# A change to a kernel

A Trainium2 kernel in Tile. Each change is traced through the code before it is run; then its result is given, and at the end why.

## The inputs

From the reference program:

~~~python
D_MODEL = 1024
BATCH = 1
SEQ = 1024
DEPTH = 2
DEC_BATCH = 8
DEC_SEQ = 8
PAST_LEN = 8192
PAGE_SIZE = 128
N_EVEN = (DEPTH + 1) // 2
N_ODD = DEPTH // 2
POOL_WINDOWS = (2, 4, 8, 16)
N_POOL_GROUPS = len(POOL_WINDOWS)
D_POOL = D_MODEL // 2
POOL_GROUP = D_POOL // N_POOL_GROUPS
POOL_BUF = max(POOL_WINDOWS) - 1
D_CONF = D_MODEL // 2
CONF_WIDTH = 31
D_GCONV = D_MODEL
GCONV_WIDTH = 3
D_FF = 2816
FFN_CONV_WIDTH = 3
N_MEM = 256
N_MEM_HEADS = 4
MEM_HEAD_DIM = D_MODEL // N_MEM_HEADS
RMS_EPS = 1e-6
LN_EPS = 1e-5
NORM_MIX_PRE, NORM_MIX_POST, NORM_X_PRE, NORM_X_POST, NORM_FFN_PRE, NORM_FFN_POST, NORM_MEM = range(7)
N_NORMS = 7
kernel_name = 'hybrid_pool_conformer_shortconv_decoder_step'
~~~

The reference program's inputs, by name, type and shape:

~~~text
x_prompt: float32 [1, 1024, 1024]
x_sample: float32 [8, 8, 1024]
state_pool: float32 [1, 8, 15, 512]
state_conf: float32 [1, 8, 30, 512]
state_gconv: float32 [1, 8, 2, 1024]
state_ffn: float32 [2, 8, 2, 2816]
cache_mem_k: float32 [2, 8, 256, 4, 256]
cache_mem_v: float32 [2, 8, 256, 4, 256]
mem_prompt: float32 [1, 256, 1024]
norm_gains: float32 [2, 7, 1024]
w_in_even: float32 [1, 1024, 1536]
w_pool: float32 [1, 4, 128, 128]
pool_scale: float32 [1, 512]
conf_w: float32 [1, 31, 512]
conf_b: float32 [1, 512]
conf_ln_g: float32 [1, 512]
conf_ln_b: float32 [1, 512]
w_out_even: float32 [1, 1024, 1024]
w_in_odd: float32 [1, 1024, 3072]
gconv_w: float32 [1, 3, 1024]
w_out_odd: float32 [1, 1024, 1024]
w_mem_q: float32 [2, 1024, 1024]
w_mem_k: float32 [2, 1024, 1024]
w_mem_v: float32 [2, 1024, 1024]
w_mem_o: float32 [2, 1024, 1024]
w_ffn_gate: float32 [2, 1024, 2816]
w_ffn_up: float32 [2, 1024, 2816]
ffn_conv_w: float32 [2, 3, 2816]
ffn_conv_b: float32 [2, 2816]
w_ffn_down: float32 [2, 2816, 1024]
~~~

## The kernel

This version passes the check below. Parts that the changes do not touch are left out, as marked.

~~~python
import concourse.bass as bass
import concourse.tile as tile
from concourse import mybir
F32 = mybir.dt.float32
F32R = mybir.dt.float32r
I32 = mybir.dt.int32
AF = mybir.ActivationFunctionType
ALU = mybir.AluOpType
AX = mybir.AxisListType
P = 128
D = 1024
KC = 8
NP = 512
NS = 64
# ... lines 15 to 22 left out
NM = 256
# ... lines 24 to 40 left out
class Half:
    def __init__(self, i):
        self.i = i
        self.n = NP if i == 0 else N2
        if i == 0:
            self.banks = [(0, NP)]
        else:
            self.banks = [(0, HB), (HB, HB)]
# ... lines 49 to 58 left out
class Times:
# ... lines 60 to 62 left out
    def __init__(self):
# ... lines 64 to 68 left out
        self.held = {"vector": [], "gpsimd": []}
# ... lines 70 to 89 left out
    def start(self, engine, outs, ins):
# ... lines 91 to 93 left out
        for a in outs:
# ... lines 95 to 98 left out
    def port(self, engine, t, ns):
        for a, b in self.held["gpsimd" if engine == "vector" else "vector"][-100:]:
            if a <= t < b:
                t = b
        self.held[engine].append((t, t + ns))
        return t
    def run(self, engine, ns, outs, ins, port=False):
        t = self.start(engine, outs, ins)
# ... lines 107 to 117 left out
        for a in outs:
            self.note(a, t, engine)
class Engine:
# ... lines 121 to 156 left out
    def __getattr__(self, op):
        f = getattr(self.eng, op)
        def call(*args, **kw):
            aps = [a for a in args if hasattr(a, "tensor")]
            outs = [kw["out"]] if "out" in kw else [aps.pop(0)]
            if "accum_out" in kw:
                outs.append(kw["accum_out"])
# ... lines 164 to 166 left out
            self.times.run(self.name, self.cost(op, outs[0], ins, kw), outs, ins,
# ... lines 168 to 177 left out
        self.name, self.live, self.freed, self.times = name, tk.live, tk.freed, tk.times
        self.live[name] = self.live.get(name, 0) + 1
# ... lines 180 to 189 left out
        self.slots = [None] * 4
# ... lines 191 to 202 left out
        self.slots = [None] * 4
class Ops:
    def __init__(self, tk, n, name, made=KC):
        self.tk, self.n, self.name, self.made, self.started = tk, n, name, made, False
        self.slots = [None] * KC
# ... lines 208 to 211 left out
    def clear(self):
        self.slots = [None] * KC
# ... lines 214 to 222 left out
class Trunk:
    def __init__(self, tc, t, pools):
        self.tc, self.t = tc, t
        self.times = Times()
        self.live, self.freed = {}, []
# ... lines 228 to 231 left out
        self.order, self.raw, self.ready = [], [], []
        self.n_load = self.n_split = self.n_used = 0
# ... lines 234 to 239 left out
    def slack(self, engine, most=None):
        while self.times.free[engine] - self.now > (BACKLOG if most is None else most):
            yield "step"
    def after(self, *aps):
        while self.now < max(self.times.ready(a) for a in aps) + MARGIN:
            yield "step"
    def pipe(self, n, stages, cond=None, src=None):
        done = [0] * len(stages)
        times = [[0.0] * n for _ in stages]
        while done[-1] < n:
# ... lines 250 to 263 left out
                some = True
            yield None if some else "step"
    def s(self, shape, dt, name):
        if self.count() >= NSLOT["s"]:
            raise RuntimeError("slots: %s for %s" % ({k: n for k, n in self.live.items() if n}, name))
        return Slot(self, shape, dt, name)
    def count(self):
        return sum(self.live.values())
    def room(self, n):
        return self.count() + n + max(2, sum(th.reserve + th.keep for th in self.threads)) <= NSLOT["s"]
    def tt(self, n=594, name="t"):
        return self.times.tile(self.T.tile([P, n], F32, tag="t", name=name), "t", NSLOT["t"])
    def bank(self, shape=(P, 512), name="b"):
        return self.times.tile(self.B.tile(list(shape), F32, tag="b", name=name, bufs=BANKS), "b", BANKS)
    def const(self, name, i, n=1):
        off = CONST_COLS[name][0]
        return self.cst[:, off + i:off + i + n]
    def gain(self, l, g, c):
        return self.const("gain", (l * 7 + g) * 8 + c)
    def load_to(self, i):
        while self.n_load < min(i, len(self.order)):
            w = self.times.tile(self.W.tile([P, 1024], F32, tag="w", name="wraw"), "w", NSLOT["w"])
            self.nc.sync.dma_start(w, self.t["w"][_INDEX[self.order[self.n_load]]])
            self.raw.append(w)
            self.n_load += 1
    def split_to(self, i):
        nc = self.nc
        while self.n_split < min(i, len(self.order)):
            self.load_to(self.n_split + 1)
            w = self.raw.pop(0)
            if self.order[self.n_split][0] in WHOLE:
                self.ready.append(w)
                self.n_split += 1
                continue
            hi = self.times.tile(self.W.tile([P, 1024], F32R, tag="w", name="whi"), "w", NSLOT["w"])
            nc.scalar.activation(out=hi, in_=w, func=AF.Copy)
            unit = self.order[self.n_split]
            self.n_split += 1
            if unit in self.kept:
                self.ready.append([hi, unit])
                continue
            lo = self.times.tile(self.W.tile([P, 1024], F32R, tag="w", name="wlo"), "w", NSLOT["w"])
            nc.vector.tensor_tensor(out=lo, in0=w, in1=hi.bitcast(F32), op=ALU.subtract)
            self.ready.append([hi, lo])
# ... lines 308 to 322 stand in the diff
                nc.sync.dma_start(lo.bitcast(F32), self.kept[w[1]])
                w[1] = lo
        return self.ready.pop(0)
    def background(self):
        some = False
        for rank in range(3):
            if rank == 1:
                some = self.background_splits() or some
            for th, gen in [(x, g) for x in self.turn for g in x.bg if self.rank.get(g, 0) == rank]:
                while True:
                    try:
                        r = next(gen)
                    except StopIteration:
                        th.bg.remove(gen)
                        break
                    if r == "step":
                        break
                    some = True
        return some
    def background_splits(self):
        some = False
        free = self.times.free
        while (self.raw and self.n_split < self.n_used + AHEAD[0] and self.times.ready(self.raw[0]) <= self.now
               and max(free["vector"], free["scalar"]) - self.now <= SPLIT_BACKLOG):
            self.split_to(self.n_split + 1)
            some = True
        return some
    def can_run(self, th):
        w = th.want
        if w is None:
            return True
        if w == "bg":
            return not th.bg
        if w[0] == "wait":
            return w[1]()
        if w[0] == "slots":
            return self.count() + w[1] + sum(x.keep for x in self.threads) <= NSLOT["s"]
        raise ValueError(w)
    def schedule(self, script):
        idle = 0
        for i, th in enumerate(script):
            self.turn = sorted(self.threads, key=lambda x: script.index(x, i) if x in script[i:] else len(script))
            phase = th.phase
            while th.phase == phase:
                if self.can_run(th):
                    th.want = next(th.gen)
                    if th.want == "phase":
                        th.want = None
                        th.phase += 1
                    elif th.want == "pe":
                        th.want = None
                    else:
                        continue
                    self.background()
                    idle = 0
                else:
                    idle = 0 if self.background() else idle + 1
                    self.idle(100)
                    if idle > 2000:
                        raise RuntimeError(
                            "stuck: %s, %s" % ([(x.name, x.phase, x.want, len(x.bg)) for x in self.threads],
                                               {k: n for k, n in self.live.items() if n}))
    def mm3(self, out, w, x, start, stop):
        nc = self.nc
        nc.tensor.matmul(out, lhsT=w[0], rhs=x[0], start=start, stop=False)
        nc.tensor.matmul(out, lhsT=w[0], rhs=x[1], start=False, stop=False)
        nc.tensor.matmul(out, lhsT=w[1], rhs=x[0], start=False, stop=stop)
    @staticmethod
    def wk(w, k):
        return w[0][:, k * P:(k + 1) * P], w[1][:, k * P:(k + 1) * P]
    def proj(self, w, xs, H):
        out = []
        for o, n in H.banks:
            b = self.bank()
            for k in range(KC):
                if xs.made <= k:
                    self.wait_made(xs, k)
                x = xs[k]
                self.mm3(b[:, :n], self.wk(w, k), (x[:, 0, o:o + n], x[:, 1, o:o + n]), k == 0, k == KC - 1)
                if k in MID:
# ... lines 403 to 408 stand in the diff
            if xs.made > k:
                return
            self.idle(100)
        raise RuntimeError("stuck at a chunk")
    def started(self, xs):
        if xs.made >= READY and self.count() + KC - xs.made <= NSLOT["s"]:
            xs.started = True
        return xs.started
    def split(self, dst, src):
        nc = self.nc
        nc.scalar.activation(out=dst[:, 0], in_=src, func=AF.Copy)
        nc.vector.tensor_tensor(out=dst[:, 1], in0=src, in1=dst[:, 0].bitcast(F32), op=ALU.subtract)
    def rstd_gen(self, acc, n, out, dim, eps):
        nc = self.nc
        offs = []
        o = 0
        while o < n:
            offs.append((o, min(P, n - o)))
            o += P
        nt = len(offs)
        yield from self.after(acc)
        ps = self.bank(name="psum_s")
        for j, (o, m) in enumerate(offs):
            o = o + m - P
            nc.tensor.matmul(ps[:, j:j + 1], lhsT=acc[:, o:o + P], rhs=self.ones[:, 0:1])
        r = self.rsqrt(ps[:, :nt], nt, dim, eps)
        yield from self.after(r)
        for o, m in self.spans(n):
            pb = self.bank(name="psum_r") if out is not None else self.norm_bank()
            for i in range(o // P, -(-(o + m) // P)):
                w = min(P, o + m - i * P)
                nc.tensor.matmul(pb[:, i * P - o:i * P - o + w], lhsT=r[:, i:i + 1].to_broadcast([P, P]),
                                 rhs=self.ident[:, P - w:], start=True, stop=True)
            if out is not None:
                nc.scalar.activation(out=out[:, o:o + m], in_=pb[:, :m], func=AF.Copy)
        yield
        return (pb if out is None else out)[:, :n]
    def norm_bank(self):
        return self.times.tile(self.B.tile([P, 512], F32, tag="n", name="psum_n"), "n", 1)
    def rs(self, n):
        return self.tt(name="rs") if n > 512 else None
    @staticmethod
    def spans(n):
        return [(o, min(512, n - o)) for o in range(0, n, 512)]
# ... lines 453 to 468 left out
    def square_add(self, acc, src, n, c, before=None):
# ... lines 470 to 478 left out
    def prenorm_gen(self, H, l, g, ops, x, acc=None):
        nc, n = self.nc, H.n
        if acc is None:
            acc = self.tt(name="acc")[:, :n]
            yield from self.pipe(KC, self.squares(acc, x, n), src=lambda c: x[c])
        r = yield from self.rstd_gen(acc, n, self.rs(n), D, RMS_EPS)
        hs = {}
        def gained(c):
# ... lines 487 to 489 left out
            ops[c]
        def high(c):
            nc.scalar.activation(out=ops[c][:, 0], in_=hs[c], func=AF.Copy)
        def low(c):
            nc.vector.tensor_tensor(out=ops[c][:, 1], in0=hs.pop(c), in1=ops[c][:, 0].bitcast(F32), op=ALU.subtract)
            ops.made = c + 1
        yield from self.pipe(KC, [("vector", gained), ("scalar", high), ("vector", low)],
                             lambda: self.room(1) or ops.started and self.count() < NSLOT["s"])
# ... lines 498 to 508 left out
    def postnorm_gen(self, H, l, g, x, y, acc, y_out=None):
# ... lines 510 to 519 left out
                nc.sync.dma_start(y_out[:, c - 1:c + 1, :], x.pair(c // 2))
        stages = [("vector", gained), ("vector", add)]
        acc2 = None
        if y_out is None:
            acc2 = self.tt(name="acc")[:, :n]
            stages += self.squares(acc2, x, n)
        yield from self.pipe(KC, stages)
        y.clear()
        return acc2
    def chain_gen(self, H, l, g, y, acc, l2, g2, ops, src, dst, y_out=None):
        x = Chunks(self, H.n, "x")
        while not self.room(4):
            yield "step"
        self.load_x(x, src)
        acc2 = yield from self.postnorm_gen(H, l, g, x, y, acc, y_out)
        if y_out is None:
            for i in range(4):
                self.nc.sync.dma_start(dst[:, 2 * i:2 * i + 2, :], x.pair(i))
            yield from self.prenorm_gen(H, l2, g2, ops, x, acc2)
        x.clear()
    def load_x(self, x, src):
        for i in range(4):
            self.nc.sync.dma_start(x.pair(i), src[:, 2 * i:2 * i + 2, :])
    def out_proj(self, th, H, name, ops, y, acc):
        nc = self.nc
        added = None
        for c in range(KC):
            w = self.take((name, c))
            banks = self.proj(w, ops, H)
            yc = y[c]
            for b, (o, n) in zip(banks, H.banks):
                nc.scalar.activation(out=yc[:, o:o + n], in_=b[:, :n], func=AF.Copy)
            added = self.square_add(acc[:, :H.n], yc, H.n, c, added)
            yield "pe"
        added()
        ops.clear()
    def even_in(self, th, H, ops, cat):
        nc = self.nc
        us = [None] * 4
        cbs = [self.s([P, 2, H.n], F32, "cb") for _ in range(2)]
        ready = [0] * 4
        L = CW - 1
        th.bg.append(self.conv_gen(H, us, cbs, ready))
        self.rank[th.bg[-1]] = CONV_RANK + H.i
# ... lines 564 to 574 stand in the diff
            u = self.s([P, L + NP + NB * (L + 8) if H.i else L + NP], F32, "u")
            us_ = None
            if H.i == 0:
                nc.gpsimd.memset(u[:, 0:L], 0.0)
            else:
                nc.gpsimd.tensor_copy(out=u[:, 0:L], in_=self.carry_u[:, c, :])
                us_ = u[:, L + NP:].rearrange("p (b t) -> p b t", t=L + 8)
                nc.sync.dma_start(us_[:, :, 0:L], self.t["st_conf"][:, c])
            for bi, bo, n, to, kind in H.pieces:
                dst, like = u[:, L + to:L + to + n], lambda a: a
                if kind == "s":
                    dst, like = us_[:, :, L:], lambda a: a.rearrange("p (b t) -> p b t", t=8)
                nc.vector.tensor_tensor(out=dst, in0=like(b1[bi][:, bo:bo + n]), in1=like(sg[:, to:to + n]),
                                        op=ALU.mult)
            b1 = b2 = None
            if H.i == 0:
                nc.gpsimd.tensor_copy(out=self.carry_u[:, c, :], in_=u[:, NP:NP + L])
            else:
                nc.gpsimd.dma_start(self.t["o_conf_p"][:, c], u[:, NP:NP + L])
                nc.gpsimd.dma_start(self.t["o_conf_s"][:, c], us_[:, :, 8:])
            us[c] = (u, u[:, :L + NP], us_)
            del u
            yield "phase"
        pls = []
        for g in range(4):
            yield ("slots", 1)
            w = self.take(("in_even", g))
            b1 = self.proj(w, ops, H)
            pls.append(self.s([P, 2, H.n], F32R, "pl"))
            self.pool_chunk(th, H, g, b1, pls)
            yield "pe"
        ops.clear()
        yield "phase"
        yield "bg"
        if H.i == 0:
            self.wpool = self.s([P, 2, 4, P], F32R, "wpool")
            self.split(self.wpool.t, self.wp)
        for g in range(4):
            yield ("slots", 1)
            sc = self.const("pool_scale", g)
            x, c = pls[g], cat[g]
            for o, n in H.banks:
                b = self.bank()
                self.mm3(b[:, :n], (self.wpool[:, 0, g, :], self.wpool[:, 1, g, :]),
# ... lines 619 to 626 left out
    def pool_chunk(self, th, H, g, banks, pls):
# ... lines 628 to 630 left out
        bufs = [self.tt(name="sa")[:, :PB + NP]]
# ... lines 632 to 641 left out
        for bi, bo, n, to, kind in H.pieces:
            src = banks[bi][:, bo:bo + n]
# ... lines 644 to 654 left out
        outs = [pd[:, :NP]] if H.i == 0 else [pd[:, :NP], pd[:, NP:N2].rearrange("p (b t) -> p b t", t=8)]
        for (e, bufs), out, n in zip(parts, outs, (PB + NP, PB + 8)):
            src, d, i = e, 1, 0
            while d < w:
# ... lines 659 to 677 left out
    def conv_gen(self, H, us, cbs, ready):
        left, gens = list(CONV_ORDER), []
        while left or gens:
            while left and len(gens) < 2 and us[left[0]] is not None and self.times.ready(us[left[0]][1]) <= self.now:
# ... lines 682 to 688 left out
            for g in list(gens):
                if next(g, "end") == "end":
                    gens.remove(g)
            yield
    def conv_chunk(self, H, c, uv, cb, ready):
        nc = self.nc
        _, u, us_ = uv
# ... lines 696 to 708 left out
    def ln_gen(self, H, cbs, ready, cat):
# ... lines 710 to 712 left out
        while len(seen) < 4:
# ... lines 714 to 724 left out
        for o, m in H.banks:
            b = self.bank(name="mu")
            nc.tensor.matmul(b[:, :m], lhsT=self.ones, rhs=acc[:, o:o + m])
            mus.append(b)
        def centre(c):
            for b, (o, m) in zip(mus, H.banks):
# ... lines 731 to 742 left out
                                    op=ALU.subtract)
        yield from self.pipe(4, [("vector", scale), ("scalar", silu), ("vector", low)], lambda: self.room(1))
        cbs.clear()
    def taps(self, ext, cv, n, ws, bias=None):
        nc = self.nc
        if bias is None:
            nc.scalar.activation(out=cv[:, :n], in_=ext[:, 0:n], func=AF.Copy, scale=ws[0])
        else:
            nc.scalar.activation(out=cv[:, :n], in_=ext[:, 0:n], func=AF.Identity, scale=ws[0], bias=bias)
        for j in (1, 2):
            nc.vector.scalar_tensor_tensor(out=cv[:, :n], in0=ext[:, j:j + n], scalar=ws[j], in1=cv[:, :n],
                                           op0=ALU.mult, op1=ALU.add)
    def ext_prefix(self, H, ext, carry, c, st):
        nc = self.nc
        if H.i == 0:
            nc.gpsimd.memset(ext[:, 0:2], 0.0)
        else:
            nc.gpsimd.tensor_copy(out=ext[:, 0:2], in_=carry[:, c, :])
            nc.gpsimd.tensor_copy(out=ext[:, 514:594].rearrange("p (b t) -> p b t", t=10)[:, :, 0:2],
                                  in_=st[:, c, :].rearrange("p (b t) -> p b t", t=2))
    def ext_states(self, H, ext, carry, c, outc):
        nc = self.nc
        if H.i == 0:
            nc.gpsimd.tensor_copy(out=carry[:, c, :], in_=ext[:, NP:NP + 2])
        else:
            nc.gpsimd.tensor_copy(out=outc[:, c, 0:2], in_=ext[:, NP:NP + 2])
            nc.gpsimd.tensor_copy(out=outc[:, c, 2:18].rearrange("p (b t) -> p b t", t=2),
                                  in_=ext[:, 514:594].rearrange("p (b t) -> p b t", t=10)[:, :, 8:])
    def ext_views(self, H, ext, sh):
        out = []
        for bi, bo, n, to, kind in H.pieces:
            if kind == "p":
                out.append((bi, slice(bo, bo + n), slice(to, to + n), ext[:, sh + to:sh + to + n], lambda a: a))
            else:
                v = ext[:, 514:594].rearrange("p (b t) -> p b t", t=10)[:, :, sh:sh + 8]
                out.append((bi, slice(bo, bo + n), slice(to, to + n), v,
                            lambda a: a.rearrange("p (b t) -> p b t", t=8)))
        return out
    def odd_in(self, th, H, ops, yv):
        nc = self.nc
        ne = NP if H.i == 0 else 592
        st = outc = None
        if H.i == 1:
            st = self.times.tile(self.T.tile([P, 8, 16], F32, tag="t", name="st_g"), "t", NSLOT["t"])
            nc.sync.dma_start(st, self.t["st_gconv"])
# ... lines 788 to 801 stand in the diff
                nc.vector.tensor_tensor(out=v, in0=like(bc[bi][:, bs]), in1=like(xs[:, ts]), op=ALU.mult)
            self.ext_states(H, ext, self.carry_g, c, outc)
            cv = self.tt(name="cv")
            self.taps(ext, cv, ne, [self.const("gconv_w", c * 3 + j) for j in range(3)])
            yield "pe"
            yield ("slots", 1)
            w = self.take(("in_odd", 8 + c))
            bb = self.proj(w, ops, H)
            z = self.tt(name="z")[:, :H.n]
            for bi, bs, ts, v, like in self.ext_views(H, cv, 0):
                nc.vector.tensor_tensor(out=like(z[:, ts]), in0=like(bb[bi][:, bs]), in1=v, op=ALU.mult)
            self.split(yv[c], z)
            if c == 7:
                ops.clear()
                th.reserve = 0
                if H.i == 1:
                    nc.gpsimd.dma_start(self.t["o_gconv"], outc)
            yield "phase"
    def kv_thread(self, th):
        nc = self.nc
        mem = [self.s([P, 4, NM], F32, "mem") for _ in range(2)]
        for i in range(2):
            nc.sync.dma_start(mem[i].t, self.t["mem"][:, 4 * i:4 * i + 4, :])
            self.load_to(i + 1)
        todo, made, normed = [], [], []
        def chunk(c):
            return mem[c // 4][:, c % 4, :]
        def norm_gen():
            acc = self.tt(name="acc")[:, :NM]
            yield from self.pipe(KC, self.squares(acc, [chunk(c) for c in range(KC)], NM), src=chunk)
            rm = yield from self.rstd_gen(acc, NM, self.tt(name="rm"), D, RMS_EPS)
            def scaled(c):
                nc.vector.tensor_tensor(out=chunk(c), in0=chunk(c), in1=rm, op=ALU.mult)
                normed.append(c)
            yield from self.pipe(KC, [("vector", scaled)])
        def op_gen(l, ops):
            while len(normed) < KC:
                yield "step"
            def gained(c):
                nc.scalar.activation(out=ops[c], in_=chunk(c), func=AF.Copy, scale=self.gain(l, MEM, c))
                made.append(l)
            yield from self.pipe(KC, [("scalar", gained)], src=chunk)
        def out_gen():
            for l in range(2):
                for kind in "kv":
                    for c in range(KC):
                        while not todo:
# ... lines 849 to 866 left out
        for l in range(2):
            yield ("slots", 2)
            mop = [self.s([P, 4, NM], F32, "mop") for _ in range(2)]
            mops[l] = [mop[c // 4][:, c % 4] for c in range(KC)]
# ... lines 871 to 874 left out
            yield ("wait", lambda: l in made)
            for kind in "kv":
                for c in range(KC):
                    yield ("wait", lambda: len(todo) < 4)
                    w = self.take(("%s%d" % (kind, l), c))
                    b = self.bank()
                    for k in range(KC):
                        yield ("wait", lambda: made.count(l) > k)
                        nc.tensor.matmul(b[:, :NM], lhsT=w[:, k * P:(k + 1) * P], rhs=mops[l][k], start=k == 0,
                                         stop=k == KC - 1)
# ... lines 885 to 888 left out
                    if kind == "v" and c == KC - 1:
                        del mop, mops[l]
                    yield "phase" if c % 2 else "pe"
    def turn_v(self, l, h, v):
        nc = self.nc
        b = self.bank((P, 2, DH))
# ... lines 895 to 901 left out
    def load_head(self, l, h, values):
        nc = self.nc
        raw = self.tt(name="kvraw")[:, :2 * NM].rearrange("p (c n) -> p c n", n=NM)
        if values:
            nc.sync.dma_start(raw, self.vd[l][:, :, h * DH:(h + 1) * DH].rearrange("k p d -> p k d"))
        else:
            nc.sync.dma_start(raw, self.kd[l][:, 2 * h:2 * h + 2, :])
        yield from self.after(raw)
        yield from self.free(1)
        o = self.s([P, 2, 2, NM], F32R, "kv")
        self.split(o, raw)
        yield from self.after(o.t)
        return o
    def softmax(self, bank, pr, nt, m=P):
# ... lines 916 to 918 left out
        nc.vector.tensor_reduce(out=mx[:, :nt], in_=bank, axis=AX.X, op=ALU.max, negate=True)
        nc.vector.tensor_scalar(out=mx[:, :nt], in0=mx[:, :nt], scalar1=sc, scalar2=None, op0=ALU.mult)
        sm = self.R.tile([P, 4], F32, tag="sm", name="sm")[:m]
        for j in range(nt):
            nc.scalar.activation(out=pr[:, j, :], in_=bank[:, j, :], func=AF.Exp, scale=sc, bias=mx[:, j:j + 1],
# ... lines 924 to 928 left out
    def free(self, n):
        while self.count() + n > NSLOT["s"]:
            yield "step"
    def scores_gen(self, l, q, done, pr):
        for h in range(NH):
            while done[0] <= h or len(pr) > 1:
                yield "step"
            yield from self.free(4)
            x = [self.s([P, 2, NP], F32R, "qx") for _ in range(2)]
            k = yield from self.load_head(l, h, False)
            yield from self.after(q[2 * h], q[2 * h + 1])
            for dc in range(2):
                yield from self.slack("scalar")
                yield from self.slack("vector")
                self.split(x[dc].t, q[2 * h + dc][:, :NP])
# ... lines 944 to 946 left out
            for half in range(2):
                yield from self.slack("vector")
                yield from self.slack("scalar")
                b = self.bank((P, 2, NM))
                for j in range(2):
                    t0 = (half * 2 + j) * P
                    for dc in range(2):
                        self.mm3(b[:, j, :], (x[dc][:, 0, t0:t0 + P], x[dc][:, 1, t0:t0 + P]),
                                 (k[:, 0, dc, :], k[:, 1, dc, :]), dc == 0, dc == 1)
# ... lines 956 to 959 left out
    def outputs_gen(self, l, pr, o):
        nc = self.nc
        for h in range(NH):
            while h not in pr:
# ... lines 964 to 969 left out
            pts = [self.s([P, 2, NP], F32R, "pt") for _ in range(2)]
            for kc in range(2):
                yield from self.slack("vector")
                b = self.bank()
# ... lines 974 to 976 left out
                yield
            p = pr[h] = None
            del pr[h]
            yield from self.after(pts[0].t, pts[1].t)
            for dc in range(2):
                yield from self.slack("scalar")
                b = self.bank()
                for kc in range(2):
                    self.mm3(b, (v[:, 0, kc, dc * P:(dc + 1) * P], v[:, 1, kc, dc * P:(dc + 1) * P]),
                             (pts[kc][:, 0, :], pts[kc][:, 1, :]), kc == 0, kc == 1)
                nc.scalar.activation(out=o[2 * h + dc][:, :NP], in_=b, func=AF.Copy)
                yield
            v = pts = None
    def attention_gen(self, th, l, H, q, done, out):
        nc = self.nc
        pr = {}
        parts = [[self.scores_gen(l, q, done, pr), self.outputs_gen(l, pr, q)]]
        if H.i:
            smp = Samples(self, l, q)
            parts.append([smp.loader(), smp.scores(), smp.outputs()])
        for gens in parts:
            while gens:
                some = False
                for g in list(gens):
                    try:
                        some = next(g) is None or some
                    except StopIteration:
                        gens.remove(g)
                        some = True
                if not some:
                    yield "step"
                else:
                    yield
        th.keep = 0
        def high(c):
            nc.scalar.activation(out=out[c][:, 0], in_=q[c], func=AF.Copy)
        def low(c):
            nc.vector.tensor_tensor(out=out[c][:, 1], in0=q[c], in1=out[c][:, 0].bitcast(F32), op=ALU.subtract)
        yield from self.pipe(KC, [("scalar", high), ("vector", low)], lambda: self.room(1), src=lambda c: q[c])
    def attend(self, th, H, l, ops, out):
        nc = self.nc
        q, done = Chunks(self, H.n, "q"), [0]
        th.keep = KEEP
        th.bg.append(self.attention_gen(th, l, H, q, done, out))
# ... lines 1021 to 1029 stand in the diff
                    yield "pe"
            done[0] = h + 1
            if h == NH - 1:
                ops.clear()
            yield "phase"
        yield "bg"
    def ffn(self, th, H, l, ops, ys, acc, last=None):
        nc = self.nc
        ne = NP if H.i == 0 else 592
        st = outc = None
        if H.i == 1:
            st = self.times.tile(self.T.tile([P, NF, 16], F32, tag="t", name="st_f"), "t", NSLOT["t"])
            nc.sync.dma_start(st, self.t["st_ffn"][l])
            outc = self.times.tile(self.T.tile([P, NF, 18], F32, tag="t", name="out_f"), "t", NSLOT["t"])
        zs = {}
        def down(f0):
            z = [zs.pop(f0), zs.pop(f0 + 1)]
            if f0 == NF - 2 and last is not None:
                ws = [self.take(("down%d" % l, f0 + i)) for i in range(2)]
                for o, n in H.banks:
                    added = None
                    for c in range(KC):
                        b = self.bank()
                        for i in range(2):
                            self.mm3(b[:, :n], self.wk(ws[c // 4], (c % 4) * 2 + i),
                                     (z[i][:, 0, o:o + n], z[i][:, 1, o:o + n]), i == 0, i == 1)
                        yc = ys[c][:, o:o + n]
                        nc.vector.tensor_tensor(out=yc, in0=yc, in1=b[:, :n], op=ALU.add)
                        added = self.square_add(acc[:, o:o + n], yc, n, c, added)
                        if c % 4 == 3:
                            yield "pe"
                    added()
                    th.bg.append(last(o, n))
                return
            added = None
            for c in range(KC):
                if c % 4 == 0:
                    w = self.take(("down%d" % l, f0 + c // 4))
                for o, n in H.banks:
                    b = self.bank()
                    for i in range(2):
                        self.mm3(b[:, :n], self.wk(w, (c % 4) * 2 + i), (z[i][:, 0, o:o + n], z[i][:, 1, o:o + n]),
                                 i == 0, i == 1)
                    if f0 == 0:
                        nc.scalar.activation(out=ys[c][:, o:o + n], in_=b[:, :n], func=AF.Copy)
                    else:
                        nc.vector.tensor_tensor(out=ys[c][:, o:o + n], in0=ys[c][:, o:o + n], in1=b[:, :n],
                                                op=ALU.add)
                if f0 == NF - 2:
                    added = self.square_add(acc[:, :H.n], ys[c], H.n, c, added)
                if c == 3:
                    yield "pe"
            if added:
                added()
# ... lines 1084 to 1091 stand in the diff
                nc.scalar.activation(out=v, in_=like(bg_[bi][:, bs]), func=AF.Copy)
            self.ext_states(H, ext, self.carry_f, f, outc)
            cv = self.tt(name="cv")
            self.taps(ext, cv, ne, [self.const("ffn_w", (l * NF + f) * 3 + j) for j in range(3)],
                      self.const("ffn_b", l * NF + f))
# ... lines 1097 to 1104 stand in the diff
            zs[f] = self.s([P, 2, H.n], F32R, "z")
            self.split(zs[f], z)
            yield "phase"
            if f % 2 == 0 and f > 0:
                if f == 2:
                    yield ("slots", 4)
                    ys.all()
                yield from down(f - 2)
                yield "phase"
        ops.clear()
        th.reserve = 0
        yield from down(NF - 2)
        if H.i == 1:
            nc.gpsimd.dma_start(self.t["o_ffn"][l], outc)
    def half_thread(self, th, H):
        def chunks(name):
            return Chunks(self, H.n, name)
        def ops(name):
            return Ops(self, H.n, name)
        xd = self.xd[H.i]
        h = Ops(self, H.n, "h", 0)
        x = chunks("x")
        yield ("slots", 4)
        self.load_x(x, self.t["x%d" % H.i])
        th.bg.append(self.prenorm_gen(H, 0, MIX_PRE, h, x))
        yield "phase"
        yield ("wait", lambda: self.started(h))
        x = None
        for l in range(2):
            cat = ops("cat")
            if l == 0:
                yield from self.even_in(th, H, h, cat)
            else:
                yield from self.odd_in(th, H, h, cat)
            yield ("slots", 4)
            y = chunks("y").all()
            acc = self.tt(name="acc")
            yield from self.out_proj(th, H, ("out_even", "out_odd")[l], cat, y, acc)
            h = Ops(self, H.n, "h", 0)
            th.bg.append(self.chain_gen(H, l, MIX_POST, y, acc, l, X_PRE, h,
                                        self.t["x%d" % H.i] if l == 0 else xd, xd))
            yield "phase"
            yield ("wait", lambda: self.started(h))
            o = ops("o")
# ... lines 1149 to 1173 left out
    def last_gen(self, H, y, acc, x, o, n, y_out):
# ... lines 1175 to 1189 left out
        yield from self.pipe(KC, [("vector", gained), ("vector", add)])
    def run(self):
# ... lines 1192 to 1216 left out
        for word in SCRIPT.split():
            n, _, times = word.partition("*")
            for _ in range(int(times or 1)):
# ... lines 1220 to 1223 left out
        while any(th.bg for th in self.threads):
            self.background()
# ... lines 1226 to 1230 left out
def layer_units(l):
    if l == 0:
        u = [[("in_even", o + c) for o in (4, 8)] for c in (0, 3, 2, 1)]
        u += [[("in_even", c) for c in range(4)], [("out_even", c) for c in range(8)]]
    else:
        u = [[("in_odd", o + c) for o in (0, 16, 8)] for c in range(8)]
# ... lines 1237 to 1240 left out
    for f in range(NF):
        u.append([("gate%d" % l, f), ("up%d" % l, f)])
# ... lines 1243 to 1249 left out
class Samples:
    def __init__(self, tk, l, o):
        self.tk, self.l, self.o = tk, l, o
        self.raw, self.parts, self.pr = {}, {}, {}
        self.order = [(kind, h, i) for h in range(NH) for kind in "kv" for i in range(4)]
    def blocks(self, name):
        tk = self.tk
        z = [tk.s([P, NB * (2 * ZS + 8)], F32R, name) for _ in range(2)]
# ... lines 1258 to 1269 left out
    def load(self, job):
# ... lines 1271 to 1273 left out
        self.raw[job] = t
    def cut(self, job):
        tk, nc = self.tk, self.tk.nc
        raw = self.raw.pop(job)
        hi, lo = (tk.s([P, 1024], F32R, "cache") for _ in range(2))
        nc.scalar.activation(out=hi.t, in_=raw.t, func=AF.Copy)
        nc.vector.tensor_tensor(out=lo.t, in0=raw.t, in1=hi.t.bitcast(F32), op=ALU.subtract)
        self.parts[job] = (hi, lo)
    def loader(self):
        tk = self.tk
        jobs, raw = list(self.order), []
        while jobs or raw:
            while jobs and len(raw) < CACHE_AHEAD and tk.count() + 3 + len(raw) + (CACHE_ROOM if raw else 0) <= NSLOT["s"]:
                raw.append(jobs.pop(0))
                self.load(raw[-1])
            if (raw and len(self.parts) < CUT_AHEAD and tk.times.ready(self.raw[raw[0]].t) <= tk.now
# ... lines 1290 to 1292 left out
                self.cut(raw.pop(0))
# ... lines 1294 to 1296 left out
    def product(self, kind, h, zs, banks):
        tk = self.tk
        for i in range(4):
            while (kind, h, i) not in self.parts:
# ... lines 1301 to 1304 left out
            if not banks:
                banks.append(tk.bank())
            for j in range(2):
                o = (2 * i + j) * 2 * ZS
                for c in range(2):
                    x = slice((2 * j + c) * 256, (2 * j + c + 1) * 256)
                    for part in (hi.t, lo.t):
                        tk.nc.tensor.matmul(banks[0][:, :256], lhsT=zs[c][:, o:o + 2 * ZS], rhs=part[:, x],
# ... lines 1313 to 1321 left out
    def scores(self):
# ... lines 1323 to 1325 left out
        for h in range(NH):
            yield from tk.slack("vector")
            for dc in range(2):
                self.fill(qz[dc], self.o[2 * h + dc][:, NP:])
            banks = []
            yield from self.product("k", h, qz, banks)
            sc = tk.tt(name="ssc")[:NS, :NM]
            self.rows(banks[0], sc)
# ... lines 1334 to 1339 left out
    def outputs(self):
# ... lines 1341 to 1343 left out
        for h in range(NH):
            while h not in self.pr:
                yield "step"
            yield from tk.after(self.pr[h], ptz[0].t, ptz[1].t)
            b = [tk.bank() for _ in range(2)]
# ... lines 1349 to 1354 left out
            banks = []
            yield from self.product("v", h, ptz, banks)
            so = tk.tt(name="so")
            self.rows(banks[0], so[:NS, :DH])
            yield from tk.after(so)
            for dc in range(2):
                b = tk.bank()
                nc.tensor.transpose(b[:, :NS], so[:NS, dc * P:(dc + 1) * P], tk.ident[:NS, :NS])
                nc.scalar.activation(out=self.o[2 * h + dc][:, NP:], in_=b[:, :NS], func=AF.Copy)
# ... lines 1364 to 1366 left out
AHEAD = (3, 2)
# ... lines 1368 to 1371 left out
MUST = 3
# ... lines 1373 to 1375 left out
KEPT = ("in_even", "out_even", "q0", "o0")
# ... lines 1377 to 1383 left out
def _units():
    u = [("in_even", c) for c in range(12)] + [("out_even", c) for c in range(8)]
    u += [("in_odd", c) for c in range(24)] + [("out_odd", c) for c in range(8)]
    for l in range(2):
        u += [("%s%d" % (n, l), c) for n in "qokv" for c in range(8)]
        u += [("%s%d" % (n, l), c) for n in ("gate", "up", "down") for c in range(NF)]
    return u
_INDEX = {u: i for i, u in enumerate(_units())}
N_UNITS = len(_INDEX)
IN_SHAPES = {
    "w": (N_UNITS, P, 1024), "wpool": (P, 4, P), "consts": (P, N_CONST),
    "x0": (P, KC, NP), "x1": (P, KC, N2), "mem": (P, KC, NM),
# ... lines 1396 to 1398 left out
OUT_SHAPES = {
    "y0": (P, KC, NP), "y1": (P, KC, N2),
    "o_pool_p": (P, 4, PB), "o_pool_s": (P, 4, NB, PB), "o_conf_p": (P, 4, CW - 1), "o_conf_s": (P, 4, NB, CW - 1),
    "o_gconv": (P, 8, 18), "o_ffn": (2, P, NF, 18), "o_memk": (2, P, KC, NM), "o_memv": (2, 2, P, D),
}
def build(tc, t):
    from contextlib import ExitStack
    with ExitStack() as ctx:
# ... lines 1407 to 1413 left out
        with tc.manual_schedule():
            k = Trunk(tc, t, (S, T, W, B, C, R))
            k.DR = DR
            k.kd = [DR.tile([P, KC, NM], F32, name="kd%d" % l) for l in range(2)]
            k.vd = [DR.tile([2, P, D], F32, name="vd%d" % l) for l in range(2)]
            k.xd = [DR.tile([P, KC, h.n], F32, name="xd%d" % h.i) for h in k.halves]
            k.run()
NSLOT = {"s": 30, "t": 11, "w": 10}
def lay_out(inp):
    import numpy as np
    i = {k: np.asarray(v) for k, v in inp.items()}
    def units(w):
# ... lines 1426 to 1429 left out
    src = {"in_even": units(i["w_in_even"][0]), "out_even": units(i["w_out_even"][0]),
           "in_odd": units(i["w_in_odd"][0]), "out_odd": units(i["w_out_odd"][0])}
    for l in range(2):
        src["q%d" % l] = units(i["w_mem_q"][l])
        src["o%d" % l] = units(i["w_mem_o"][l])
        src["k%d" % l] = units(i["w_mem_k"][l])
        src["v%d" % l] = units(i["w_mem_v"][l])
        src["gate%d" % l] = units(i["w_ffn_gate"][l])
        src["up%d" % l] = units(i["w_ffn_up"][l])
# ... lines 1439 to 1444 left out
    xs = cm(i["x_sample"].reshape(NS, D))
    d = {"w": w, "wpool": i["w_pool"][0].transpose(1, 0, 2)}
    d["x0"] = xp[:, :, :NP]
    d["x1"] = np.concatenate([xp[:, :, NP:], xs], axis=2)
# ... lines 1449 to 1464 left out
    for g, wd in enumerate(WINDOWS):
# ... lines 1466 to 1478 left out
def lay_back(r):
# ... lines 1480 to 1498 left out
    outs = (y_p, y_s, pool_p, conf_p, gconv_p, ffn_p, mem_k, mem_v, pool_s, conf_s, gconv_s, ffn_s)
    return tuple(np.ascontiguousarray(o) for o in outs)
# ... lines 1501 to 1515 left out
~~~

## The check

Each version is built for the chip and then run in the instruction-level simulator with its race detector on. The run must end, and the outputs must be finite and agree with the reference within bounds. A version can fail by a data race, a semaphore race, a deadlock, NaN or inf, wrong values, a read of memory that it has not written, or a refusal by the build. The simulator fills memory that was never written with NaN and refuses most reads of bytes that still belong to an earlier tile. Tile gives a tile its slot at its first write; tiles of one tag take their slots in the order in which the code first writes them, while other ready work may be reordered; a deadlock over slots is found when the kernel is built. The race detector takes semaphore waits and drains, with what follows from them, as order. Queue order serves between TensorE's matmuls and transposes, except in the row-tile case below; on another engine it does not order a compute instruction's write after an earlier compute instruction's read, whatever the distance. It also counts as data races, when nothing orders them, two engines on one PSUM bank and 32-partition quadrant, reads included; two matmuls from different row tiles of one tiling mode into one bank and quadrant; and two Pool instructions in which different Q7 cores both read or both write the same 16 partitions, the cores being counted from each operand's start partition. A wait on an engine's compute instruction covers its earlier compute instructions. Most reads of SBUF or PSUM bytes last written under another tensor's name are refused, padding included.

## Change 1, to the kernel above

~~~diff
--- before.py
+++ after.py
@@ -308,15 +308,15 @@
             if unit[0] in KEPT:
                 self.kept[unit] = self.DR.tile([P, 1024], F32, name="lo_%s_%d" % unit)
                 nc.gpsimd.dma_start(self.kept[unit], lo.bitcast(F32))
-    def take(self, unit):
+    def take(self, unit, held=0):
         nc = self.nc
         assert self.order[self.n_used] == unit
         self.n_used += 1
         self.split_to(self.n_used)
-        while (self.n_split < self.n_used - 1 + MUST and self.raw
+        while (self.n_split < self.n_used - held - 1 + MUST and self.raw
                and self.times.ready(self.raw[0]) <= self.now + SPLIT_BACKLOG):
             self.split_to(self.n_split + 1)
-        self.load_to(self.n_used - 1 + AHEAD[0] + AHEAD[1])
+        self.load_to(self.n_used - held - 1 + AHEAD[0] + AHEAD[1])
         for w in self.ready[:LOW_AHEAD]:
             if isinstance(w, list) and isinstance(w[1], tuple):
                 lo = self.times.tile(self.W.tile([P, 1024], F32R, tag="w", name="wlo"), "w", NSLOT["w"])
@@ -403,6 +403,24 @@
                     self.background()
             out.append(b)
         return out
+    def proj_two(self, units, xs, H):
+        if xs.made == KC:
+            for u in units:
+                yield self.proj(self.take(u), xs, H)
+            return
+        ws = [self.take(u, i) for i, u in enumerate(units)]
+        self.n_used -= len(units) - 1
+        outs = [[self.bank() for _ in H.banks] for _ in units]
+        for k in range(KC):
+            if xs.made <= k:
+                self.wait_made(xs, k)
+            x = xs[k]
+            for w, banks in zip(ws, outs):
+                for b, (o, n) in zip(banks, H.banks):
+                    self.mm3(b[:, :n], self.wk(w, k), (x[:, 0, o:o + n], x[:, 1, o:o + n]), k == 0, k == KC - 1)
+                self.background()
+        self.n_used += len(units) - 1
+        yield from outs
     def wait_made(self, xs, k):
         for _ in range(1000):
             self.background()
@@ -564,11 +582,10 @@
         th.bg.append(self.ln_gen(H, cbs, ready, cat))
         for c in (0, 3, 2, 1):
             yield ("slots", 1)
-            w = self.take(("in_even", 4 + c))
-            b1 = self.proj(w, ops, H)
+            two = self.proj_two([("in_even", 4 + c), ("in_even", 8 + c)], ops, H)
+            b1 = next(two)
             yield "pe"
-            w = self.take(("in_even", 8 + c))
-            b2 = self.proj(w, ops, H)
+            b2 = next(two)
             sg = self.tt(name="sg")
             for b, (o, n) in zip(b2, H.banks):
                 nc.scalar.activation(out=sg[:, o:o + n], in_=b[:, :n], func=AF.Sigmoid)
@@ -788,14 +805,13 @@
             outc = self.times.tile(self.T.tile([P, 8, 18], F32, tag="t", name="out_g"), "t", NSLOT["t"])
         for c in range(8):
             th.reserve = 9 - c
-            w = self.take(("in_odd", c))
-            bx = self.proj(w, ops, H)
+            two = self.proj_two([("in_odd", c), ("in_odd", 16 + c)], ops, H)
+            bx = next(two)
             xs = self.tt(name="xin")
             for b, (o, n) in zip(bx, H.banks):
                 nc.scalar.activation(out=xs[:, o:o + n], in_=b[:, :n], func=AF.Copy)
             yield "pe"
-            w = self.take(("in_odd", 16 + c))
-            bc = self.proj(w, ops, H)
+            bc = next(two)
             ext = self.tt(name="ext")
             self.ext_prefix(H, ext, self.carry_g, c, st)
             for bi, bs, ts, v, like in self.ext_views(H, ext, 2):
@@ -1021,9 +1037,9 @@
         self.rank[th.bg[-1]] = ATT_RANK
         for h in range(NH):
             yield ("slots", 1)
+            two = self.proj_two([("q%d" % l, 2 * h + dc) for dc in range(2)], ops, H)
             for dc in range(2):
-                w = self.take(("q%d" % l, 2 * h + dc))
-                banks = self.proj(w, ops, H)
+                banks = next(two)
                 for b, (o, n) in zip(banks, H.banks):
                     nc.scalar.activation(out=q[2 * h + dc][:, o:o + n], in_=b[:, :n], func=AF.Copy)
                 if dc == 0:
@@ -1084,8 +1100,8 @@
             yield "pe"
         for f in range(NF):
             th.reserve = max(0, 4 - len(zs)) + (4 if f < 3 else 0)
-            w = self.take(("gate%d" % l, f))
-            bg_ = self.proj(w, ops, H)
+            two = self.proj_two([("gate%d" % l, f), ("up%d" % l, f)], ops, H)
+            bg_ = next(two)
             ext = self.tt(name="ext")
             self.ext_prefix(H, ext, self.carry_f, f, st)
             for bi, bs, ts, v, like in self.ext_views(H, ext, 2):
@@ -1097,8 +1113,7 @@
             nc.scalar.activation(out=cv[:, :ne], in_=cv[:, :ne], func=AF.Silu)
             yield "pe"
             yield ("slots", 1)
-            w = self.take(("up%d" % l, f))
-            bu = self.proj(w, ops, H)
+            bu = next(two)
             z = self.tt(name="z")[:, :H.n]
             for bi, bs, ts, v, like in self.ext_views(H, cv, 0):
                 nc.vector.tensor_tensor(out=like(z[:, ts]), in0=like(bu[bi][:, bs]), in1=v, op=ALU.mult)
~~~

### Trace

1. The hunks in order.
- `take`: new argument `held`, lowering the split-ahead and load-ahead limits; touches tag "w" (10 slots), `n_used`, `ready`.
- `proj_two`: new generator. With `xs.made == KC` it calls `take` and `proj` lazily per unit. Otherwise it takes both units, draws `2 * len(H.banks)` tiles of tag "b" and interleaves the matmuls over k.
- `even_in`, `odd_in`, `attend`, `ffn`: each pair of `take`/`proj` becomes two `next(two)` calls; tags "w" and "b".

2. Which path runs when? `Ops.__init__` has `made=KC` by default; `h = Ops(self, H.n, "h", 0)` starts at 0 and `low(c)` sets `ops.made = c + 1`. The thread resumes on `self.started(h)`, which needs `xs.made >= READY`. The joint path therefore occurs only while the prenorm is still producing chunks, mostly on the first trip of each loop. Later trips take the lazy path: first `next(two)` evaluates `self.proj(self.take(u0), ...)`, second `next(two)` evaluates `take(u1)` at the point where the old code did. With `held=0` the limits equal the old ones. The lazy path reproduces the old instruction stream.

3. Does `assert self.order[self.n_used] == unit` hold in the joint path? With `n_used = m`: `take(u0, 0)` gives m+1, `take(u1, 1)` needs `order[m+1] == u1`. The old code took the same units consecutively within one phase, and `schedule` loops `while th.phase == phase` on one thread, so no other thread's `take` lies between them. `layer_units` lists (4+c, 8+c), (c, 16+c, 8+c), (gate, up) in that order. After the loop `n_used` goes m+1 → m+2 before `yield from outs`. In `odd_in` the third `take(("in_odd", 8 + c))` then sees m+2, which is its index. The printed `background` and `background_splits` call `split_to`, never `take`, so the lowered count meets no assertion.

4. Does `take(u1, 1)` return a complete pair? `split_to(self.n_used)` uses the true m+2, so u1 is split or queued. After that call `ready[0]` is u1, since u0 was popped. For a kept unit the entry is `[hi, unit]`, and the loop `for w in self.ready[:LOW_AHEAD]` loads `wlo` from `self.kept[w[1]]` before the pop. That DRAM tile was written by `nc.gpsimd.dma_start(self.kept[unit], lo.bitcast(F32))` when the first half split the unit, and membership in `self.kept` is set at that same place. The read follows a traced write of the same tile.

5. Slots of tag "w": can holding two units overrun 10? Limits while u0 (index m) is held, old code: `take` splits up to m+3 exclusive (`n_used - 1 + MUST`), loads up to m+5; `background_splits` splits while `n_split < n_used + 3` = m+4, needing `self.raw`. Worst count: units m..m+3 split, 8 tiles, raw m+4, 1 tile; total 9, and a split in progress needs raw + hi + lo. Splitting m+3: three pairs (6) + raws m+3, m+4 (2) + hi, lo (2) = 10. New code: `take(u1, 1)` has n_used m+2, held 1: split limit m+3, load limit m+5, identical. During the k loop `n_used` is m+1, so the background limit is m+4. The window m..m+4 is unchanged, and both held units lie in it. After the loop `n_used` is m+2, with all matmuls of m and m+1 already traced. The peak stays 10.

6. One difference: the `LOW_AHEAD` loop runs a second time, one entry further on, while u0 is held. For kept units it turns `[hi]` into hi + lo for a unit already split inside the window m..m+3; step 5 already counted two tiles per split unit and kept units need no `wlo` at split time. The count is not exceeded. `LOW_AHEAD` itself is left out.

7. Banks: how many tiles of tag "b" are live? Half 0 has one bank per unit, so 2; half 1 has two, so 4. First writes occur at k=0 in the order u0 bank 0, u0 bank 1, u1 bank 0, u1 bank 1, the order of creation. `even_in` held b1 and b2 together already, 4 tiles for half 1. In `odd_in`, `attend` and `ffn` the old peak was 2 open tiles; now 4 are open across the k loop. The Trainium skill, "PSUM — Partial Sum Buffer", gives 8 banks per partition, and tag "n" takes one, so `BANKS` is at most 7; its value is left out.

8. Can background work wrap the "b" slots onto an open tile? A deadlock needs background generators to hold or first-write more than `BANKS - 4` tiles at once while the four are unread. Background tiles traced during the loop: the own prenorm is past `rstd_gen` once `made >= READY`, so it uses no bank. The other thread's `rstd_gen` reads `ps` through `rsqrt` in the same step and, where `out` is given, copies `pb` in the same step; `scores_gen` and `outputs_gen` read each bank right after the matmuls. `ln_gen` holds `mus` (1 or 2) over `centre`; `product` holds one over its yields. During half 1's joint path the other thread is half 0: its `mus` is 1 tile and `Samples` exists only `if H.i`. Live then: 4 + about 2. In `attend` the own `attention_gen` waits on `done[0] <= h`. During half 0's joint path: 2 own, half 1's background perhaps 2 to 4. Both fit 7; the margin cannot be formed exactly.

9. In `ffn`, `bu` now stays unread across `yield "pe"` and `yield ("slots", 1)`; in `odd_in`, `bc` across `yield "pe"`. By then `bg_`/`bx` are read by the traced `AF.Copy`, so only 1 or 2 tiles are held while background runs. The reads of `bu` and `bc` follow in the same phase.

10. Accumulation flags. Each bank has its own tile, padded to a bank; `mm3` sets `start` on the first matmul at k=0 and `stop` at k=7. The same skill page states that a first matmul clears the bits only of its own bank, so interleaved groups in different banks leave each other alone. The `mm3` matmuls of `proj_two` use the full 128 rows, so no row-tile rule applies to them. Readers of each bank come after its last matmul, on one engine per bank as before: `b1`, `bc`, `bu` on VectorE, `b2`, `bx`, `bg_`, q banks on ScalarE.

11. Reads of `x = xs[k]`: `wait_made(xs, k)` returns only when `xs.made > k`, set in `low(c)` after both `ops[c][:, 0]` and `ops[c][:, 1]` are written. `started` checked `count() + KC - xs.made <= NSLOT["s"]` for the remaining chunks. The `background()` calls, 16 per joint path, could let other generators take "s" slots earlier, but they guard with `room`, `free` or a `count()` test, and `wait_made` ran background in the old code too. In `attend`, `q[2 * h + dc]` is still written before `done[0] = h + 1`.

12. Weighing. No race, unwritten read or wrong sum follows from the printed lines. The possible faults are a slot deadlock on tag "b" (step 8, unquantified) and then on tag "w". The riskiest new access is the second unit's weights held through the loop; `self.n_used -= len(units) - 1` with `held` keeps the window at 10 slots. The forecast is a pass, with a build-time deadlock as the residual risk.

Verdict before the run: it passes the check (chance of passing: 77 in 100).

### Result

The version passed the check. It also gave the right result on a Trainium2 chip.

## Why change 1 passed

A near version deadlocked:

~~~text
DeadlockException: Deadlock detected!
Tile whi_243 (needed by I-244, InstActivation from kernel.py::165) is waiting for a slot of tag 'w' of pool 'w' (bufs=10); all of that tag's slots are held by whi_178, whi_192, whi_198, whi_204, wlo_180, wlo_194, wlo_200, wlo_206, wraw_190, wraw_210.
If the tiles on a line above must be live at the same time, raise bufs= for their tag or give some of them another tag.
  line 1525, in kernel: with tile.TileContext(nc) as tc:
~~~

From that version to this one:

~~~diff
--- before.py
+++ after.py
@@ -309,13 +309,13 @@
                 self.kept[unit] = self.DR.tile([P, 1024], F32, name="lo_%s_%d" % unit)
                 nc.gpsimd.dma_start(self.kept[unit], lo.bitcast(F32))
-    def take(self, unit):
+    def take(self, unit, held=0):
         nc = self.nc
         assert self.order[self.n_used] == unit
         self.n_used += 1
         self.split_to(self.n_used)
-        while (self.n_split < self.n_used - 1 + MUST and self.raw
+        while (self.n_split < self.n_used - held - 1 + MUST and self.raw
                and self.times.ready(self.raw[0]) <= self.now + SPLIT_BACKLOG):
             self.split_to(self.n_split + 1)
-        self.load_to(self.n_used - 1 + AHEAD[0] + AHEAD[1])
+        self.load_to(self.n_used - held - 1 + AHEAD[0] + AHEAD[1])
         for w in self.ready[:LOW_AHEAD]:
             if isinstance(w, list) and isinstance(w[1], tuple):
@@ -409,5 +409,6 @@
                 yield self.proj(self.take(u), xs, H)
             return
-        ws = [self.take(u) for u in units]
+        ws = [self.take(u, i) for i, u in enumerate(units)]
+        self.n_used -= len(units) - 1
         outs = [[self.bank() for _ in H.banks] for _ in units]
         for k in range(KC):
@@ -419,4 +420,5 @@
                     self.mm3(b[:, :n], self.wk(w, k), (x[:, 0, o:o + n], x[:, 1, o:o + n]), k == 0, k == KC - 1)
                 self.background()
+        self.n_used += len(units) - 1
         yield from outs
     def wait_made(self, xs, k):
~~~

The weak place was tag "w" of pool "w" (`bufs=10`). In the joint path of `proj_two`, units m and m+1 both keep their hi and lo tiles until the k loop ends. The look-ahead limits, however, are computed from `n_used`.

In the near version `n_used` stood at m+2 during the loop. `take` then loaded units below m+6, and `background_splits` split units below m+5. The message fits that count. It lists four `whi` and four `wlo` tiles (likely units m to m+3) and two `wraw` tiles (likely m+4 and m+5), which makes 10, and `whi_243` needed an eleventh. That copy likely stood on ScalarE ahead of the `high(c)` copies that the held units' matmuls needed, so no slot came free. The build found the deadlock and gave no program.

In this version, `self.load_to(self.n_used - held - 1 + AHEAD[0] + AHEAD[1])` keeps the load limit at m+5. `self.n_used -= len(units) - 1` keeps the background split limit at m+4. The peak comes while splitting m+3: three pairs, two raws, hi and lo, 6 + 2 + 2 = 10.

The deciding rule comes from the message and the code: tiles of one tag that must be live together may not exceed `bufs`. In the four changed loops the old code met it by holding one unit at a time.

The trace in hindsight. Step 5 decided it. Its limits (split m+3 in `take`, load m+5, background split m+4) and its peak of 10 hold on recount, and the near version's message shows the same tag overrun once `held` and the lowered `n_used` are missing. Step 8 was wrong on two points that did not decide the result. The prenorm past `rstd_gen` uses no tile of tag "b", but in half 0 `rs(n)` is `None` for n = 512, so `rstd_gen` hands it the PSUM tile of tag "n" and "no bank" is false there. The step also counted only the two half threads and left out `kv_thread`, which draws `self.bank()` and has background generators of its own.

Step 6 rested on the left-out `LOW_AHEAD`, step 2 on the left-out `READY`, and steps 7 and 8 on the left-out `BANKS` and the unseen lines of `Samples`; "4 + about 2" was an estimate. The result settles that neither tag "b" nor tag "w" deadlocks in this schedule. The spare margin on "b" remains uncounted.

To carry over. When a change keeps two weight units live where one was live before, recount the tag's peak (held pairs, split-ahead pairs, raw loads, and the split in progress) against `bufs`. Check that every look-ahead limit derived from the use counter, including the background one, is still anchored at the oldest held unit.
